# A change to a kernel

A Trainium2 kernel in Tile for eight cores. Each change is traced through the code before it is run; then its result is given, and at the end why.

## The inputs

From the reference program:

~~~python
D_MODEL = 1024
BATCH = 1
SEQ = 512
DEPTH = 1
GRID_W = 64
N_HEADS = 16
HEAD_DIM = D_MODEL // N_HEADS
ATTN_WIDTH = N_HEADS * HEAD_DIM
WIN_ROWS = 8
WIN_COLS = 16
Q_COLS = 16
K_COLS = 32
N_CBLK = GRID_W // Q_COLS
LRU_WIDTH = D_MODEL
LRU_BLOCKS = 16
LRU_BLOCK = LRU_WIDTH // LRU_BLOCKS
LRU_C = 8.0
CONV_W = 4
CONV_LEFT = 2
D_FF = 2816
FFN_RES = 0.5
EPS = 1e-6
IN_WIDTH = 2 * LRU_WIDTH + 3 * ATTN_WIDTH + 2 * D_MODEL
kernel_name = 'hybrid_rglru_natten_macaron_block'
_drawn_inputs = setup_float32
def setup_float32(seed: int = 0) -> dict:
    key = jax.random.key(0)
    ks = jax.random.split(key, 20)
    f32 = jnp.float32
    nrm = lambda k, shape, s: jax.random.normal(k, shape, f32) * s
    u = jax.random.uniform(ks[10], (DEPTH, 2, LRU_WIDTH), f32, minval=0.9, maxval=0.999)
    sg = u ** (1.0 / LRU_C)
    lru_lambda = jnp.log(sg) - jnp.log1p(-sg)
    return {
        'x': jax.random.normal(ks[0], (BATCH, SEQ, D_MODEL), f32),
        'norm_ffn1': 1.0 + nrm(ks[1], (DEPTH, D_MODEL), 0.02),
        'w_ffn1_gu': nrm(ks[2], (DEPTH, D_MODEL, 2 * D_FF), D_MODEL ** -0.5),
        'w_ffn1_down': nrm(ks[3], (DEPTH, D_FF, D_MODEL), D_FF ** -0.5),
        'norm_mix': 1.0 + nrm(ks[4], (DEPTH, D_MODEL), 0.02),
        'w_in': nrm(ks[5], (DEPTH, D_MODEL, IN_WIDTH), D_MODEL ** -0.5),
        'conv_w': nrm(ks[6], (DEPTH, CONV_W, LRU_WIDTH), CONV_W ** -0.5),
        'conv_b': nrm(ks[7], (DEPTH, LRU_WIDTH), 0.01),
        'lru_w_gates': nrm(ks[8], (DEPTH, 2, 2, LRU_BLOCKS, LRU_BLOCK, LRU_BLOCK), LRU_BLOCK ** -0.5),
        'lru_b_gates': nrm(ks[9], (DEPTH, 2, 2, LRU_WIDTH), 0.1),
        'lru_lambda': lru_lambda,
        'q_norm': 1.0 + nrm(ks[11], (DEPTH, HEAD_DIM), 0.02),
        'k_norm': 1.0 + nrm(ks[12], (DEPTH, HEAD_DIM), 0.02),
        'rel_pos_bias': nrm(ks[13], (DEPTH, N_HEADS, 2 * WIN_ROWS - 1, 2 * WIN_COLS - 1), 0.1),
        'w_out': nrm(ks[14], (DEPTH, D_MODEL, D_MODEL), D_MODEL ** -0.5),
        'norm_ffn2': 1.0 + nrm(ks[15], (DEPTH, D_MODEL), 0.02),
        'w_ffn2_gu': nrm(ks[16], (DEPTH, D_MODEL, 2 * D_FF), D_MODEL ** -0.5),
        'w_ffn2_down': nrm(ks[17], (DEPTH, D_FF, D_MODEL), D_FF ** -0.5),
    }
def setup_float32(seed=0):
    import zlib
    import numpy as np
    out = dict(_drawn_inputs(seed))
    spreads = {}
    factors = {'norm_ffn1': 5.866,
     'norm_mix': 6.441,
     'lru_b_gates': 4.611,
     'q_norm': 8.0,
     'k_norm': 8.0,
     'rel_pos_bias': 26.106,
     'norm_ffn2': 24.843,
     'conv_b': 5.657}
    for name, (base, spread) in spreads.items():
        noise = np.random.default_rng([zlib.crc32(name.encode()), seed]).standard_normal(out[name].shape)
        drawn = base * np.exp(spread * noise) if base else spread * noise
        out[name] = __import__('jax').numpy.asarray(drawn.astype(out[name].dtype))
    for name, factor in factors.items():
        out[name] = (out[name] * factor).astype(out[name].dtype)
    return out
def setup_inputs():
    return {k: jnp.asarray(v).astype(jnp.bfloat16) for k, v in setup_float32(0).items()}
~~~

## The kernel

This version passes the check below. Parts that the changes do not touch are left out, as marked.

~~~python
import concourse.bass as bass
import concourse.tile as tile
from concourse import mybir
_AX = ("core_a", "core_b", "hbm")
S = 512
D = 1024
FF = 2816
FFC = FF // 8
NH = 2
W = S // NH
CA = 254
MT = [128, 128, 96]
MO = [0, 128, 256]
EPS = 1e-6
LN4 = 1.3862943611198906
GELU_C = 0.7978845608028654
BF = mybir.dt.bfloat16
F32 = mybir.dt.float32
I32 = mybir.dt.int32
ALU = mybir.AluOpType
AF = mybir.ActivationFunctionType
AX = mybir.AxisListType
ET = mybir.EngineType
SET_RSQ = "abs_reciprocal_sqrt_and_small"
SET_SILU = "silu_and_others"
SET_EXP = "exp_and_others"
SET_LN = "natural_log_exp_and_others"
KS = [0, 8, 24, 32]
KIND = [0, 1, 1, 2]
G_XR, G_GR, G_Q, G_K, G_V, G_GA, G_GB = range(7)
def input_shard_spec() -> dict[str, tuple]:
    return {
        "w_ffn1_down": (None, _AX, None),
        "norm_mix": (None, _AX),
        "conv_w": (None, None, _AX),
        "conv_b": (None, _AX),
        "lru_w_gates": (None, None, None, _AX, None, None),
        "lru_b_gates": (None, None, None, _AX),
        "lru_lambda": (None, None, _AX),
        "rel_pos_bias": (None, _AX, None, None),
        "w_out": (None, None, _AX),
        "norm_ffn2": (None, _AX),
        "w_ffn2_down": (None, _AX, None),
    }
def nat(ap, h):
    return ap.rearrange("p (r h c) -> p h r c", h=NH, c=64 // NH)[:, h]
def rc(ap):
    return ap.rearrange("p (r c) -> p r c", c=64 // NH)
def r64(ap):
    return ap.rearrange("p (r c) -> p r c", c=64)
def kernel(tc: tile.TileContext, ins: dict, outs: list) -> None:
# ... lines 52 to 60 left out
    ):
        spool = tc.sbuf_pool(name="start", bufs=1)
        sp = spool.__enter__()
        def mm(dt=F32):
            return pp.tile([128, 512], dt, name="mm", tag="mm", bufs=6)
        def tpt():
            return pp.tile([128, 8, 128], BF, name="tp", tag="tp", bufs=2)
        def tpf():
            return pp.tile([128, 512], F32, name="tpf", tag="tp", bufs=2)
        recv1 = [cp.tile([128, 8, W], BF, name=f"recv1_{h}") for h in range(NH)]
        x1g = [cp.tile([128, 8, W], BF, name=f"x1g{h}") for h in range(NH)]
        yg = [cp.tile([128, 8, W], BF, name=f"yg{h}") for h in range(NH)]
        x2g = [cp.tile([128, 8, W], BF, name=f"x2g{h}") for h in range(NH)]
        ssc = [cp.tile([128, 8, 2], F32, name=f"ssc{i}") for i in range(4)]
        recv2 = [cp.tile([128, 8, 128], BF, name=f"recv2_{q}") for q in range(4)]
        outg = [cp.tile([128, 8, 128], BF, name=f"outg{q}") for q in range(4)]
        shared = [t[:] for t in recv1 + x1g + yg + x2g + ssc + recv2 + outg]
        xt = [sp.tile([128, D], BF, name=f"xt{i}") for i in range(4)]
        wgu1 = sp.tile([128, 8, 2, FFC], BF, name="wgu1")
        g1r = sp.tile([1, D], BF, name="g1r")
        g1T = cp.tile([128, 8], F32, name="g1T")
        wgu2 = cp.tile([128, 8, 2, FFC], BF, name="wgu2")
        wd1 = cp.tile([128, 3, D], BF, name="wd1")
        wd2 = cp.tile([128, 3, D], BF, name="wd2")
        win = [cp.tile([128, 8, 128], BF, name=f"win{g}") for g in range(7)]
        wo = cp.tile([128, 8, 128], BF, name="wo")
        def load_x(i):
            nc.sync.dma_start(out=xt[i][:], in_=x[0][i * 128 : i * 128 + 128, :])
        def load_gu(wt, src, k0, k1):
            v = src[0].rearrange("(k p) (t f) -> p k t f", p=128, t=2)
            for t in range(2):
                nc.sync.dma_start(
                    out=wt[:, k0:k1, t, :], in_=v[:, k0:k1, t, bass.ds(pid * FFC, FFC)]
                )
        def load_wd(wt, src):
            nc.sync.dma_start(
                out=wt[:, 0:2, :], in_=src[0][0:256, :].rearrange("(t p) c -> p t c", p=128)
            )
            nc.sync.dma_start(out=wt[0:96, 2, :], in_=src[0][256:352, :])
        wiv = ins["w_in"][0].rearrange("(k p) (g f) -> p k g f", p=128, g=7)
        def load_win(g):
            nc.sync.dma_start(out=win[g][:], in_=wiv[:, :, g, bass.ds(pid * 128, 128)])
        def ctile(shape, dt, name):
            return cp.tile(shape, dt, name=name)
# ... lines 105 to 121 left out
        gmix = ctile([128, 1], F32, "gmix")
        gff2 = ctile([128, 1], F32, "gff2")
        hgff2 = ctile([128, 1], F32, "hgff2")
        convb = ctile([128, 1], F32, "convb")
# ... lines 126 to 132 left out
        TB = 265
        tbr = ctile([128, 2, TB], BF, "tbr")
        rp_dr = nc.dram_tensor("rp_scratch", [1024], BF)
        tb_dr = nc.dram_tensor("tb_scratch", [2, 128, TB], BF)
# ... lines 137 to 144 left out
        biasT = ctile([128, 3, 2, 2, 128], BF, "biasT")
        x1 = ctile([128, S], F32, "x1")
        x1s = ctile([128, S], F32, "x1s")
        x2 = ctile([128, S], F32, "x2")
        x1b = [ctile([128, W], BF, f"x1b{h}") for h in range(NH)]
        x2b = [ctile([128, W], BF, f"x2b{h}") for h in range(NH)]
        xT = ctile([128, S], BF, "xT")
        xTg = ctile([128, S], F32, "xTg")
        act = [[[ctile([MT[t], W], BF, f"act{f}_{h}_{t}") for t in range(3)] for h in range(NH)] for f in range(2)]
        part1 = [ctile([128, 8, W], BF, f"part1_{h}") for h in range(NH)]
        hT = [sp.tile([128, 8, W], BF, name=f"hT{h}") for h in range(NH)]
        ms = ctile([128, 4], F32, "ms")
# ... lines 157 to 159 left out
        rstd1b = sp.tile([128, S], F32, name="rstd1b")
        coll = tc.collective(replica_groups=[list(range(8))], shared_outs=shared, sems=len(shared))
        man = tc.manual_schedule(engines={ET.PE, ET.Activation, ET.SP, ET.Pool, ET.DVE})
        with coll as cc, man:
            sems = list(cc.sems)
            def ag(dst, src, repeat=None, rearrange=None):
                sem = sems.pop(0)
                kw = {"repeat": repeat} if repeat else {"rearrange": rearrange}
                inc = cc.remote_dma_broadcast_einops(dst, src, remote_sem=sem, **kw)
                cc.wait_inc(sem, inc, acquire=[dst])
            def pcol(src):
                return src.rearrange("(p o) -> p o", o=1)
            def warm(n, cols=128):
                w_ = mm()
                for i in range(n):
                    nc.tensor.matmul(
                        w_[:, 0:cols], lhsT=onesm[:],
                        rhs=onesm[:].unsqueeze(1).broadcast_to([128, cols // 128, 128]), start=True, stop=True,
                    )
            def gu_load(wt, src, k0, k1):
                load_gu(wt, src, k0, k1)
# ... lines 181 to 219 left out
            with nc.allow_non_contiguous_dma(reason="tiny"):
# ... lines 221 to 239 left out
                nc.gpsimd.dma_start(out=tbr[:], in_=tb_dr[:].rearrange("h p j -> p h j"))
            warm(22)
            gps = mm()
            for k in range(8):
                nc.tensor.matmul(
                    gps[:, k : k + 1], lhsT=g1r[0:1, k * 128 : k * 128 + 128], rhs=onesm[0:1, 0:1], start=True, stop=True
                )
            nc.vector.tensor_copy(out=g1T[:], in_=gps[:, 0:8])
            nc.vector.tensor_scalar(out=lam[:], in0=lam_b[:], scalar1=-1.0, scalar2=None, op0=ALU.mult)
            nc.vector.tensor_tensor(out=la[:], in0=lam[:], in1=lam_b[:], op=ALU.min)
            nc.scalar.activation(out=la[:], in_=la[:], func=AF.Exp)
            nc.scalar.activation(out=la[:], in_=la[:], func=AF.Ln, bias=1.0)
            nc.scalar.preload_act_table_set(SET_RSQ)
            def x_t(i, split):
                h, j = i // 2, i % 2
                tp = tpt()
                for k in range(8):
                    nc.tensor.transpose(tp[:, k, :], xt[i][:, k * 128 : k * 128 + 128], idn[:])
                sl = slice(j * 128, j * 128 + 128)
                nc.vector.tensor_tensor(
                    out=hT[h][:, 0:split, sl], in0=tp[:, 0:split, :],
                    in1=g1T[:, 0:split].unsqueeze(2).broadcast_to([128, split, 128]), op=ALU.mult,
                )
                for k in range(split, 8):
                    nc.scalar.activation(out=hT[h][:, k, sl], in_=tp[:, k, :], func=AF.Copy, scale=g1T[:, k : k + 1])
            def x_sq(i):
                sqj = sp.tile([128, D], BF, name="sqj", bufs=1)
                nc.scalar.activation(out=sqj[:], in_=xt[i][:], func=AF.Square, accum_out=ms[:, i : i + 1])
            def x_rs(h):
                sl = slice(2 * h, 2 * h + 2)
                nc.scalar.activation(
                    out=rs1[:, sl], in_=ms[:, sl], func=AF.Abs_reciprocal_sqrt, scale=1.0 / D, bias=epsq[:]
                )
            def x_bc(h):
                p_ = mm()
                for j in range(2):
                    i = 2 * h + j
                    nc.tensor.matmul(
                        p_[:, j * 128 : j * 128 + 128], lhsT=rs1[:, i : i + 1].broadcast_to([128, 128]), rhs=idf[:],
                        start=True, stop=True,
                    )
                nc.scalar.copy(out=rstd1b[:, h * W : h * W + W], in_=p_[:, 0:W])
            def gu_mm(pt_, wt, rhs, k, t, u):
                m = MT[t]
                nc.tensor.matmul(
                    pt_[:m, 0:W], lhsT=wt[:, k, u, MO[t] : MO[t] + m], rhs=rhs[:, k, :], start=(k == 0), stop=(k == 7)
                )
            def gu_evac(f, h, t, pg, pu, r_, pool=False):
                m = MT[t]
                sg = wp.tile([m, W], F32, name="sg")
                uu = wp.tile([m, W], F32, name="uu")
                nc.vector.tensor_tensor(out=sg[:], in0=pg[:m, 0:W], in1=r_[:m], op=ALU.mult)
                nc.scalar.activation(out=sg[:], in_=sg[:], func=AF.Silu)
                nc.vector.scalar_tensor_tensor(
                    out=uu[:], in0=pu[:m, 0:W], scalar=0.5, in1=r_[:m], op0=ALU.mult, op1=ALU.mult
                )
                (nc.gpsimd if pool else nc.vector).tensor_tensor(
                    out=act[f][h][t][:], in0=sg[:], in1=uu[:], op=ALU.mult
                )
            def gu(f, h, t, wt, rhs, r_, pool=False):
                pg, pu = mm(), mm()
                for u, p_ in ((0, pg), (1, pu)):
                    for k in range(8):
                        gu_mm(p_, wt, rhs, k, t, u)
                gu_evac(f, h, t, pg, pu, r_, pool)
            def mask_consts():
                nc.vector.tensor_scalar(out=pi[:], in0=pi[:], scalar1=15, scalar2=None, op0=ALU.bitwise_and)
                nc.vector.tensor_copy(out=qq[:], in_=pi[:])
                nc.vector.tensor_copy(out=kk[:], in_=kki[:])
                nc.vector.tensor_scalar(out=lo[:, 0:1], in0=qq[:], scalar1=-8.0, scalar2=0.0, op0=ALU.add, op1=ALU.max)
                nc.vector.tensor_copy(out=lo[:, 1:2], in_=qq[:])
                nc.vector.tensor_scalar(out=lo[:, 2:3], in0=qq[:], scalar1=8.0, scalar2=16.0, op0=ALU.add, op1=ALU.min)
                for j in range(3):
                    nc.vector.tensor_scalar(out=msk[:, j, :], in0=kk[:], scalar1=lo[:, j : j + 1], scalar2=None, op0=ALU.subtract)
                nc.vector.tensor_scalar(out=pen[:], in0=msk[:], scalar1=0.0, scalar2=-1e30, op0=ALU.is_lt, op1=ALU.mult)
                nc.vector.tensor_scalar(out=msk[:], in0=msk[:], scalar1=16.0, scalar2=-1e30, op0=ALU.is_ge, op1=ALU.mult)
                nc.vector.tensor_tensor(out=pen[:], in0=pen[:], in1=msk[:], op=ALU.add)
# ... lines 317 to 324 left out
            mask_consts()
            warm(8)
            P6 = [[mm() for u in range(2)] for t in range(3)]
            def gu0(k0, k1):
                for k in range(k0, k1):
                    for t in range(3):
                        for u in range(2):
                            gu_mm(P6[t][u], wgu1, hT[0], k, t, u)
# ... lines 333 to 338 left out
            for h in range(2):
                p_ = tpf()
                for j in range(2):
                    i = 2 * h + j
                    nc.tensor.matmul(
                        p_[:, j * 128 : j * 128 + 128], lhsT=rs1[:, i : i + 1].broadcast_to([128, 128]), rhs=idf[:],
                        start=True, stop=True,
                    )
                nc.scalar.copy(out=rstd1b[:, h * W : h * W + W], in_=p_[:, 0:W])
            rb = [rstd1b[:, h * W : h * W + W] for h in range(NH)]
            for t in range(3):
                gu_evac(0, 0, t, *P6[t], rb[0])
            def down1(h, s2s, last):
                for s2 in s2s:
# ... lines 353 to 361 left out
                    if s2 % 2 == 0:
                        nc.scalar.copy(out=dst, in_=p_[:])
                    else:
                        nc.vector.tensor_copy(out=dst, in_=p_[:])
                if last:
                    ag(recv1[h][:], part1[h][:], rearrange="R p S c -> S p R c")
            def x1_sq(h):
                sq = wp.tile([128, W], BF, name="sq")
                nc.scalar.activation(out=sq[:], in_=x1[:, h * W : h * W + W], func=AF.Square)
                return sq
            def sum1(h):
                sl = slice(h * W, h * W + W)
                p_ = mm()
                for r in range(8):
                    nc.tensor.matmul(p_[:, 0:W], lhsT=idn[:], rhs=recv1[h][:, r, :], start=(r == 0), stop=(r == 7))
                nc.vector.scalar_tensor_tensor(
                    out=x1b[h][:], in0=p_[:, 0:W], scalar=gmix[:], in1=xTg[:, sl], op0=ALU.mult, op1=ALU.add
                )
                ag(x1g[h][:], x1b[h][:], repeat="R p c -> S p R c")
                nc.vector.tensor_tensor(out=x1[:, sl], in0=p_[:, 0:W], in1=xT[:, sl], op=ALU.add)
            def ss_col(i, sq, act_=False):
                pss = tpf()
                for j in range(2):
                    nc.tensor.matmul(
                        pss[:, j : j + 1], lhsT=sq[:, j * 128 : j * 128 + 128], rhs=ones_col[:], start=True, stop=True
                    )
                ss = wp.tile([128, 2], F32, name="ssc_s")
                (nc.scalar.copy if act_ else nc.vector.tensor_copy)(out=ss[:], in_=pss[:, 0:2])
                ag(ssc[i][:], ss[:], repeat="R p c -> S p R c")
                return ss
            def rstd_col(i):
                m_ = wp.tile([128, 2], F32, name="msc")
                nc.vector.tensor_reduce(out=m_[:], in_=ssc[i][:].rearrange("p r c -> p c r"), axis=AX.X, op=ALU.add)
                nc.vector.tensor_scalar(out=m_[:], in0=m_[:], scalar1=1.0 / D, scalar2=EPS, op0=ALU.mult, op1=ALU.add)
                q_ = wp.tile([128, 2], F32, name="rsc")
                nc.gpsimd.tensor_tensor(out=q_[:], in0=m_[:], in1=mhalf[:], op=ALU.pow)
                return q_
            def rstd_bc(q_, act_=False):
                p_ = tpf()
                for j in range(2):
                    nc.tensor.matmul(
                        p_[:, j * 128 : j * 128 + 128], lhsT=q_[:, j : j + 1].broadcast_to([128, 128]), rhs=idf[:],
                        start=True, stop=True,
                    )
                r = wp.tile([128, W], F32, name="rstd", bufs=3)
                if act_:
                    nc.scalar.copy(out=r[:], in_=p_[:, 0:W])
                else:
                    nc.vector.tensor_copy(out=r[:], in_=p_[:, 0:W])
                return r
            def bias_pb(hh):
                pb = mm()
                nc.tensor.matmul(pb[:, 0:TB], lhsT=jdn[:], rhs=tbr[:, hh, :], start=True, stop=True)
                pbs = wp.tile([128, TB], BF, name="pbs")
                nc.scalar.copy(out=pbs[:], in_=pb[:, 0:TB])
                return pbs
            def bias_ms(hh, pb, eng):
                for j in range(3):
                    o = 16 - 8 * j
                    eng.tensor_tensor(
                        out=biasM[:, j, hh, :].rearrange("p (g r k) -> p r g k", r=8, g=2),
                        in0=bass.AP(tensor=pb[:].tensor, offset=pb[:, o : o + 1].offset, ap=[list(pb[:].ap[0]), [31, 8], [16, 2], [1, 16]]),
                        in1=pen[:, j, :].rearrange("p (g k) -> p g k", g=2).unsqueeze(1).broadcast_to([128, 8, 2, 16]),
                        op=ALU.add,
                    )
            def bias_tab(hh, eng):
                bias_ms(hh, bias_pb(hh), eng)
            def bias_mm(j):
                tp = tpt()
                for hh in range(2):
                    for g in range(2):
                        nc.tensor.transpose(tp[:, 2 * hh + g, :], biasM[:, j, hh, g * 128 : g * 128 + 128], idn[:])
                return tp
            def bias_cp(j, tp, f=nc.scalar.copy):
                f(out=biasT[:, j].rearrange("p a b c -> p (a b) c"), in_=tp[:, 0:4, :])
            nc.gpsimd.tensor_scalar(out=lam[:], in0=lam[:], scalar1=0.0, scalar2=None, op0=ALU.max)
            nc.gpsimd.tensor_tensor(out=sp4[:], in0=lam[:], in1=la[:], op=ALU.add)
            nc.gpsimd.tensor_scalar(out=sp4[:], in0=sp4[:], scalar1=4.0, scalar2=None, op0=ALU.mult)
            nc.gpsimd.tensor_scalar(
                out=qkn[:, 0:1], in0=qkn_b[:, 0:1], scalar1=0.125, scalar2=None, op0=ALU.mult
            )
            nc.gpsimd.tensor_copy(out=qkn[:, 1:2], in_=qkn_b[:, 1:2])
            nc.gpsimd.tensor_copy(out=gff2[:], in_=gff2_b[:])
            nc.gpsimd.tensor_scalar(out=hgff2[:], in0=gff2[:], scalar1=0.5, scalar2=None, op0=ALU.mult)
            nc.gpsimd.tensor_copy(out=convb[:], in_=convb_b[:])
            nc.gpsimd.tensor_copy(out=convw[:], in_=convw_b[:])
            nc.gpsimd.tensor_scalar(out=hbg[:], in0=bg_b[:], scalar1=0.5, scalar2=None, op0=ALU.mult)
            for k in range(4):
                nc.gpsimd.tensor_scalar(
                    out=dg[:, k, :], in0=idn[:], scalar1=convw[:, k : k + 1], scalar2=None, op0=ALU.mult
                )
            gu(0, 1, 0, wgu1, hT[1], rb[1])
            gu(0, 1, 1, wgu1, hT[1], rb[1])
            down1(0, range(4), True)
            tp = tpt()
            for i in range(4):
                nc.tensor.transpose(tp[:, i, :], xt[i][:, bass.ds(pid_pe * 128, 128)], idn[:])
            nc.vector.tensor_copy(out=gmix[:], in_=gmix_b[:])
            nc.vector.tensor_copy(out=xT[:], in_=tp[:, 0:4, :].rearrange("p a b -> p (a b)"))
            nc.vector.tensor_scalar(out=xTg[:], in0=xT[:], scalar1=gmix[:], scalar2=None, op0=ALU.mult)
            gu(0, 1, 2, wgu1, hT[1], rb[1])
            nc.scalar.preload_act_table_set(SET_EXP)
# ... lines 464 to 468 left out
            down1(1, range(2), False)
            s0 = ss_col(0, sq_0, True)
            nc.scalar.copy(out=win[G_V][0:1, 0, 0:1], in_=s0[0:1, 0:1])
            load_win(G_V)
            down1(1, range(2, 3), False)
            rc0 = rstd_col(0)
            down1(1, range(3, 4), True)
            bt0 = bias_mm(0)
            bias_cp(0, bt0)
            bt1 = bias_mm(1)
            bias_cp(1, bt1, nc.vector.tensor_copy)
            spool.__exit__(None, None, None)
            mpool = tc.sbuf_pool(name="mix", bufs=1, reuse_waits="tile")
            mp = mpool.__enter__()
            def mtile(name, dt=F32, shape=(128, S)):
                return mp.tile(list(shape), dt, name=name)
            xr = mtile("xr", BF, (128, S + 4))
            gl = mtile("gl")
            gin = mtile("gin")
            tga = mtile("tga")
            tgb = mtile("tgb")
            qz = [mtile(f"qz{hh}", BF) for hh in range(2)]
            kE = mtile("kE", BF)
            kO = mtile("kO", BF, (128, 384))
# ... lines 493 to 501 left out
            yl = hd[0]
            vP = mtile("vP", BF, (128, 7, 2, 65))
            rstd = [None, None]
            def rsqrt(dst, src, scale):
                nc.scalar.activation(out=dst, in_=src, func=AF.Ln, scale=scale, bias=epsq[:])
                nc.scalar.activation(out=dst, in_=dst, func=AF.Exp, scale=-0.5)
            def proj(h, g):
                p_ = mm()
                for k in range(8):
                    nc.tensor.matmul(
                        p_[:, 0:W], lhsT=win[g][:, k, :], rhs=x1g[h][:, k, :], start=(k == 0), stop=(k == 7)
                    )
                return p_
            def evac(h, dst, p_, off=0, eng=None):
                (eng or nc.vector).tensor_tensor(
                    out=dst[:, off + h * W : off + h * W + W], in0=p_[:, 0:W], in1=rstd[h][:], op=ALU.mult
                )
            def r64b(ap):
                return ap.rearrange("p (r b c) -> p b r c", b=4, c=16)
            def bb(ap):
                return ap.rearrange("p (b rc) -> p b rc", b=4)
            def blk(t_, h):
                return t_[:].rearrange("p (b rc) -> p b rc", b=4)[:, :, 64 * h : 64 * h + 64]
            def odd(dst, src, h):
                d = dst[:].rearrange("p (b r c) -> p b r c", r=8, c=16)[:, :, 4 * h : 4 * h + 4]
                e = src[:].rearrange("p (b r c) -> p b r c", r=8, c=16)[:, :, 4 * h : 4 * h + 4]
                nc.gpsimd.tensor_copy(out=d[:, :, :, 0:8], in_=e[:, 0:3, :, 8:16])
                nc.gpsimd.tensor_copy(out=d[:, :, :, 8:16], in_=e[:, 1:4, :, 0:8])
            def evac_v(h, p_):
                nc.vector.tensor_tensor(
                    out=blk(vE, h).rearrange("p b (r c) -> p b r c", c=16), in0=r64b(p_[:, 0:W]), in1=r64b(rstd[h][:]), op=ALU.mult
                )
                odd(vO, vE, h)
            def grp(e, o, j):
                t_ = o if j % 2 else e
                return t_[:, (j // 2) * 128 : (j // 2) * 128 + 128]
            def qk_sq(h, p_):
                qs = wp.tile([128, W], F32, name="qs", bufs=4)
                nc.vector.tensor_tensor(
                    out=qs[:].rearrange("p (b r c) -> p b r c", b=4, c=16), in0=r64b(p_[:, 0:W]), in1=r64b(rstd[h][:]), op=ALU.mult
                )
                q2 = wp.tile([128, W], BF, name="q2", bufs=4)
                nc.scalar.activation(out=q2[:], in_=qs[:], func=AF.Square)
                return qs, q2
            def qk_bd(pq, which, q2):
                nc.tensor.matmul(pq[:, which * W : which * W + W], lhsT=bd1[:], rhs=q2[:], start=True, stop=True)
            def qk_norm(h, qs, ks, rq):
                for dst, p0, p1 in ((qz[0], 0, 64), (qz[1], 64, 128)):
                    nc.vector.scalar_tensor_tensor(
                        out=blk(dst, h)[p0:p1], in0=bb(qs[p0:p1, :]), scalar=qkn[p0:p1, 0:1],
                        in1=bb(rq[p0:p1, 0:W]), op0=ALU.mult, op1=ALU.mult,
                    )
                nc.vector.scalar_tensor_tensor(
                    out=blk(kE, h), in0=bb(ks[:]), scalar=qkn[:, 1:2], in1=bb(rq[:, W : 2 * W]), op0=ALU.mult, op1=ALU.mult,
                )
                odd(kO, kE, h)
            def qk_rs(pq):
                rq = wp.tile([128, 2 * W], F32, name="rq", bufs=2)
                rsqrt(rq[:], pq[:], 1.0 / 64)
                return rq
            CH = [slice(0, CA), slice(CA, S)]
            def conv(c):
                sl = CH[c]
                n = sl.stop - sl.start
                pc = mm()
                for k in range(4):
                    nc.tensor.matmul(
                        pc[:, 0:n], lhsT=dg[:, k, :], rhs=xr[:, sl.start + k : sl.stop + k], start=(k == 0), stop=(k == 3)
                    )
                nc.vector.tensor_scalar(
                    out=xc[:, sl], in0=pc[:, 0:n], scalar1=convb[:], scalar2=None, op0=ALU.add
                )
            def gates_mm(c, d):
                sl = CH[c]
                n = sl.stop - sl.start
                r = []
                for g in range(2):
                    pg = mm()
                    nc.tensor.matmul(pg[:, 0:n], lhsT=wgt[:, d, g, :], rhs=xc[:, sl], start=True, stop=True)
                    r.append(pg)
                return r
            def gates_act(c, d, pgs):
                gates_th(c, d, pgs)
                gates_y(c, d)
            def gates_th(c, d, pgs):
                sl = CH[c]
                n = sl.stop - sl.start
                for g, t_ in ((0, tr), (1, ti)):
                    nc.scalar.activation(
                        out=t_[:, d, sl], in_=pgs[g][:, 0:n], func=AF.Tanh, scale=0.5, bias=hbg[:, d, g : g + 1]
                    )
            def gates_y(c, d):
                sl = CH[c]
                nc.vector.tensor_scalar(
                    out=tr[:, d, sl], in0=tr[:, d, sl], scalar1=1.0, scalar2=sp4[:, d : d + 1], op0=ALU.add, op1=ALU.mult
                )
            def lru_a(c):
                sl = CH[c]
                nc.scalar.activation(out=a_[:, :, sl], in_=tr[:, :, sl], func=AF.Exp, scale=-1.0)
                nc.gpsimd.tensor_tensor(out=a2[:, :, sl], in0=a_[:, :, sl], in1=a_[:, :, sl], op=ALU.mult)
                nc.scalar.activation(out=th[:, :, sl], in_=tr[:, :, sl], func=AF.Tanh)
            def lru_c(c):
                sl = CH[c]
                n = sl.stop - sl.start
                nc.vector.scalar_tensor_tensor(
                    out=ti[:, :, sl], in0=ti[:, :, sl], scalar=1.0,
                    in1=xc[:, sl].unsqueeze(1).broadcast_to([128, 2, n]), op0=ALU.add, op1=ALU.mult,
                )
            def lru_w(c):
                sl = CH[c]
                nc.vector.scalar_tensor_tensor(
                    out=a2[:, :, sl], in0=a2[:, :, sl], scalar=1.0, in1=th[:, :, sl], op0=ALU.add, op1=ALU.mult
                )
            def lru_s1(c, d=slice(0, 2)):
                nc.scalar.activation(out=a2[:, d, CH[c]], in_=a2[:, d, CH[c]], func=AF.Ln, bias=tiny[:])
            def lru_s2(c, d=slice(0, 2)):
                nc.scalar.activation(out=a2[:, d, CH[c]], in_=a2[:, d, CH[c]], func=AF.Exp, scale=0.5, bias=nln4[:])
            def lru_b(c, eng, d=slice(0, 2)):
                sl = CH[c]
                eng.tensor_tensor(out=ti[:, d, sl], in0=a2[:, d, sl], in1=ti[:, d, sl], op=ALU.mult)
            def scan(d, c=None):
                kw = dict(op0=ALU.mult, op1=ALU.add)
                if d == 0:
                    sl = CH[c]
                    nc.vector.tensor_tensor_scan(
                        out=hd[0][:, sl], data0=a_[:, 0, sl], data1=ti[:, 0, sl],
                        initial=0.0 if c == 0 else hd[0][:, CA - 1 : CA], **kw
                    )
                else:
                    nc.vector.tensor_tensor_scan(
                        out=hd[1][:, ::-1], data0=a_[:, 1][:, ::-1], data1=ti[:, 1][:, ::-1], initial=0.0, **kw
                    )
            def hs(h):
                return slice(h * W, h * W + W)
            def gelu_a(h):
                sl = hs(h)
                nc.scalar.activation(out=gin[:, sl], in_=gl[:, sl], func=AF.Square, scale=0.044715 ** 0.5)
                nc.vector.scalar_tensor_tensor(
                    out=gin[:, sl], in0=gin[:, sl], scalar=1.0, in1=gl[:, sl], op0=ALU.add, op1=ALU.mult
                )
            def gelu_b(h, part=3):
                sl = hs(h)
                if part & 1:
                    nc.scalar.activation(out=gin[:, sl], in_=gin[:, sl], func=AF.Tanh, scale=GELU_C)
                if part & 4:
                    nc.gpsimd.tensor_tensor(out=gin[:, sl], in0=gin[:, sl], in1=gl[:, sl], op=ALU.mult)
                    nc.gpsimd.tensor_tensor(out=gl[:, sl], in0=gin[:, sl], in1=gl[:, sl], op=ALU.add)
                if part & 2:
                    nc.vector.scalar_tensor_tensor(
                        out=gl[:, sl], in0=gin[:, sl], scalar=1.0, in1=gl[:, sl], op0=ALU.add, op1=ALU.mult
                    )
            def gg(h):
                sl = hs(h)
                nc.gpsimd.tensor_tensor(out=tga[:, sl], in0=tga[:, sl], in1=gl[:, sl], op=ALU.mult)
                nc.gpsimd.tensor_tensor(out=gl[:, sl], in0=tga[:, sl], in1=gl[:, sl], op=ALU.add)
            def gtanh(t_, h):
                sl = hs(h)
                nc.scalar.activation(out=t_[:, sl], in_=t_[:, sl], func=AF.Tanh, scale=0.5)
            yb = [cp.tile([128, W], BF, name=f"yb{h}") for h in range(NH)]
            i2 = idn[:].unsqueeze(1).broadcast_to([128, 2, 128])
            def att_s(b):
                kd, j0 = KIND[b], KS[b] // 8
                kt = kO if j0 % 2 else kE
                ps = mm()
                nc.tensor.matmul(ps[:], lhsT=idn[:], rhs=biasM[:, kd].rearrange("p a b -> p (a b)"), start=True, stop=False)
                for hh in range(2):
                    nc.tensor.matmul(
                        ps[:, hh * 256 : hh * 256 + 256],
                        lhsT=qz[hh][:, b * 128 : b * 128 + 128], rhs=kt[:, (j0 // 2) * 128 : (j0 // 2) * 128 + 256],
                        start=False, stop=(hh == 1),
                    )
                return ps
            def att_m(ps):
                nm = wp.tile([128, 2], BF, name="nm", bufs=4)
                nc.vector.tensor_reduce(
                    out=nm[:], in_=ps[:].rearrange("p (a k) -> p a k", a=2), axis=AX.X, op=ALU.max, negate=True
                )
                return nm
            def att_p(b, nm):
                kd, j0 = KIND[b], KS[b] // 8
                pT_ = mm()
                nc.tensor.matmul(
                    pT_[:], lhsT=idn[:], rhs=biasT[:, kd].rearrange("p a b c -> p (a b c)"), start=True, stop=False
                )
                for hh in range(2):
                    for g in range(2):
                        o = (hh * 2 + g) * 128
                        nc.tensor.matmul(
                            pT_[:, o : o + 128], lhsT=grp(kE, kO, j0 + 2 * g),
                            rhs=qz[hh][:, b * 128 : b * 128 + 128], start=False, stop=False,
                        )
                for hh in range(2):
                    nc.tensor.matmul(
                        pT_[:, hh * 256 : hh * 256 + 256].rearrange("p (g q) -> p g q", g=2),
                        lhsT=nm[:, hh : hh + 1].broadcast_to([128, 128]), rhs=i2, start=False, stop=(hh == 1),
                    )
                pe = wp.tile([128, 4, 128], BF, name="pe", bufs=4)
                nc.scalar.activation(out=pe[:].rearrange("p a b -> p (a b)"), in_=pT_[:], func=AF.Exp)
                return pe
            def att_o(b, pe):
                k0 = KS[b]
                po = mm()
                for hh in range(2):
                    for g in range(2):
                        nc.tensor.matmul(
                            po[:, hh * 65 : hh * 65 + 65], lhsT=pe[:, hh * 2 + g, :], rhs=vP[:, k0 // 8 + 2 * g, hh, :],
                            start=(g == 0), stop=(g == 1),
                        )
                return po
            def att_r(po):
                rsm = wp.tile([128, 2], F32, name="rsm", bufs=4)
                nc.vector.reciprocal(out=rsm[:].unsqueeze(2), in_=po[:, 0:130].rearrange("p (a d) -> p a d", a=2)[:, :, 64:65])
                return rsm
            def att_n(po, rsm):
                pov = po[:, 0:130].rearrange("p (a d) -> p a d", a=2)
                on = wp.tile([128, 2, 64], BF, name="on", bufs=4)
                for hh in range(2):
                    nc.scalar.activation(out=on[:, hh], in_=pov[:, hh, 0:64], func=AF.Copy, scale=rsm[:, hh : hh + 1])
                return on
            def att_t(on):
                tp = tpt()
                nc.tensor.transpose(tp[:, 0, :], on[:].rearrange("p a d -> p (a d)"), idn[:])
                return tp
            ya = [mtile(f"ya{h}", F32, (128, W)) for h in range(NH)]
            def att_y(b, tp):
                c0 = 16 * b
                r16 = lambda ap: ap.rearrange("p (r c) -> p r c", c=16)
                nc.vector.scalar_tensor_tensor(
                    out=rc(ya[b // 2][:])[:, :, 16 * (b % 2) : 16 * (b % 2) + 16],
                    in0=r64(tgb[:])[:, :, c0 : c0 + 16], scalar=1.0, in1=r16(tp[:, 0, :]), op0=ALU.add, op1=ALU.mult
                )
            def att_f(h):
                nc.vector.tensor_tensor(out=rc(yb[h][:]), in0=rc(ya[h][:]), in1=nat(yl[:], h), op=ALU.add)
            def yl_of(h, eng):
                v = lambda t_: nat(t_[:], h)
                eng.tensor_tensor(out=v(hd[0]), in0=v(hd[0]), in1=v(hd[1]), op=ALU.add)
                eng.tensor_tensor(out=v(yl), in0=v(hd[0]), in1=v(gl), op=ALU.mult)
            nc.gpsimd.memset(xr[:, 0:2], 0.0)
            nc.gpsimd.memset(xr[:, S + 2 : S + 4], 0.0)
            nc.gpsimd.memset(qz[0][64:128, :], 0.0)
            nc.gpsimd.memset(qz[1][0:64, :], 0.0)
            nc.gpsimd.memset(vP[:, :, :, 64:65], 1.0)
            p_xr0 = proj(0, G_XR)
            rstd[0] = rstd_bc(rc0, True)
            evac(0, xr, p_xr0, 2)
            p_q0 = proj(0, G_Q)
            qs0, q20 = qk_sq(0, p_q0)
            bt2 = bias_mm(2)
            bias_cp(2, bt2, nc.vector.tensor_copy)
            conv(0)
            sum1(1)
            g00 = gates_mm(0, 0)
            g01 = gates_mm(0, 1)
            gates_th(0, 0, g00)
            sq_1 = x1_sq(1)
            p_k0 = proj(0, G_K)
            s1 = ss_col(1, sq_1, True)
            gates_th(0, 1, g01)
            gates_y(0, 0)
            ks0, k20 = qk_sq(0, p_k0)
            gates_y(0, 1)
            p_gr0 = proj(0, G_GR)
            rc1 = rstd_col(1)
            lru_a(0)
            evac(0, gl, p_gr0)
            p_ga0 = proj(0, G_GA)
            evac(0, tga, p_ga0)
            gelu_a(0)
            gtanh(tga, 0)
            gelu_b(0, 1)
            p_gb0 = proj(0, G_GB)
            evac(0, tgb, p_gb0)
            rstd[1] = rstd_bc(rc1)
            nc.vector.tensor_copy(out=wo[0:1, 0, 0:1], in_=rstd[1][0:1, 0:1])
            nc.sync.dma_start(out=wo[:], in_=ins["w_out"][0].rearrange("(k p) c -> p k c", p=128))
            load_gu(wgu2, ins["w_ffn2_gu"], 0, 4)
            load_gu(wgu2, ins["w_ffn2_gu"], 4, 8)
            load_wd(wd2, ins["w_ffn2_down"])
            lru_w(0)
            gtanh(tgb, 0)
            pq0 = tpf()
            qk_bd(pq0, 0, q20)
            qk_bd(pq0, 1, k20)
            p_xr1 = proj(1, G_XR)
            p_q1 = proj(1, G_Q)
            nc.scalar.preload_act_table_set(SET_LN)
            rq0 = qk_rs(pq0)
            gelu_b(0, 2)
            lru_c(0)
            evac(1, xr, p_xr1, 2)
            lru_s1(0)
            qs1, q21 = qk_sq(1, p_q1)
            p_k1 = proj(1, G_K)
            lru_s2(0)
            ks1, k21 = qk_sq(1, p_k1)
            lru_b(0, nc.gpsimd)
            conv(1)
            qk_norm(0, qs0, ks0, rq0)
            pq1 = tpf()
            qk_bd(pq1, 0, q21)
            qk_bd(pq1, 1, k21)
            p_v0 = proj(0, G_V)
            rq1 = qk_rs(pq1)
            nc.scalar.preload_act_table_set(SET_EXP)
            evac_v(0, p_v0)
            scan(0, 0)
            g10 = gates_mm(1, 0)
            g11 = gates_mm(1, 1)
            p_gr1 = proj(1, G_GR)
            evac(1, gl, p_gr1)
            qk_norm(1, qs1, ks1, rq1)
            gates_act(1, 0, g10)
            gates_act(1, 1, g11)
            p_v1 = proj(1, G_V)
            lru_a(1)
            lru_c(1)
            evac_v(1, p_v1)
            p_ga1 = proj(1, G_GA)
            evac(1, tga, p_ga1)
            gelu_a(1)
            ps0 = att_s(0)
            p_gb1 = proj(1, G_GB)
            gtanh(tga, 1)
            evac(1, tgb, p_gb1)
            gelu_b(1, 1)
            gtanh(tgb, 1)
            nc.scalar.preload_act_table_set(SET_LN)
            lru_w(1)
            gelu_b(1, 4)
            nm0 = att_m(ps0)
            ps1 = att_s(1)
            gg(0)
            gg(1)
            nm1 = att_m(ps1)
            tpv = tpt()
            for j in range(7):
                nc.tensor.transpose(tpv[:, j, :], grp(vE, vO, j), idn[:])
            pe0 = att_p(0, nm0)
            ps2 = att_s(2)
            ps3 = att_s(3)
            pe1 = att_p(1, nm1)
            lru_s1(1, 1)
            lru_s2(1, 1)
            lru_s1(1, 0)
            lru_s2(1, 0)
            nc.scalar.copy(
                out=vP[:, :, :, 0:64], in_=tpv[:, 0:7, :].rearrange("p j (a d) -> p j a d", a=2)
            )
            po0 = att_o(0, pe0)
            lru_b(1, nc.vector, 1)
            rs0 = att_r(po0)
            on0 = att_n(po0, rs0)
            po1 = att_o(1, pe1)
            scan(1)
            rs1_ = att_r(po1)
            on1 = att_n(po1, rs1_)
            lru_b(1, nc.vector, 0)
            scan(0, 1)
            tp0 = att_t(on0)
            tp1 = att_t(on1)
            yl_of(0, nc.vector)
            yl_of(1, nc.gpsimd)
            att_y(0, tp0)
            att_y(1, tp1)
            att_f(0)
            ag(yg[0][:], yb[0][:], repeat="R p c -> S p R c")
            nm2 = att_m(ps2)
            warm(4)
            pe2 = att_p(2, nm2)
            nm3 = att_m(ps3)
            pe3 = att_p(3, nm3)
            po2 = att_o(2, pe2)
            rs2 = att_r(po2)
            on2 = att_n(po2, rs2)
            po3 = att_o(3, pe3)
            rs3 = att_r(po3)
            warm(6)
            on3 = att_n(po3, rs3)
            tp2 = att_t(on2)
            tp3 = att_t(on3)
            att_y(2, tp2)
            att_y(3, tp3)
            att_f(1)
            ag(yg[1][:], yb[1][:], repeat="R p c -> S p R c")
            warm(8)
            nc.scalar.preload_act_table_set(SET_SILU)
            nc.vector.tensor_scalar(out=x1s[:], in0=x1[:], scalar1=gff2[:], scalar2=None, op0=ALU.mult)
            sqs = []
            for h in range(NH):
                sl = hs(h)
                p2 = mm()
                for k in range(8):
                    nc.tensor.matmul(p2[:, 0:W], lhsT=wo[:, k, :], rhs=yg[h][:, k, :], start=(k == 0), stop=(k == 7))
                if h == 1:
                    ss_col(2, sqs[0], True)
                nc.vector.scalar_tensor_tensor(
                    out=rc(x2b[h][:]), in0=rc(p2[:, 0:W]), scalar=hgff2[:], in1=nat(x1s[:], h), op0=ALU.mult, op1=ALU.add
                )
                ag(x2g[h][:], x2b[h][:], repeat="R p c -> S p R c")
                nc.vector.scalar_tensor_tensor(
                    out=rc(x2[:, sl]), in0=rc(p2[:, 0:W]), scalar=0.5, in1=nat(x1[:], h), op0=ALU.mult, op1=ALU.add
                )
                sq = wp.tile([128, W], BF, name="sq")
                nc.scalar.activation(out=sq[:], in_=x2[:, sl], func=AF.Square)
                sqs.append(sq)
                if h == 0:
                    warm(10)
            x2r = cp.tile([128, S], BF, name="x2r")
            nc.gpsimd.tensor_copy(out=x2r[:], in_=x2[:])
            def gu2_mm(h, t):
                pg, pu = mm(), mm()
                for u, p_ in ((0, pg), (1, pu)):
                    for k in range(8):
                        gu_mm(p_, wgu2, x2g[h], k, t, u)
                return pg, pu
            def down2(h, j):
                q = 2 * h + j
                part2 = cp.tile([128, 8, 128], BF, name=f"part2_{q}")
                for fh in range(2):
                    p_ = mm()
                    for t in range(3):
                        nc.tensor.matmul(
                            p_[:], lhsT=act[1][h][t][:, j * 128 : j * 128 + 128],
                            rhs=wd2[: MT[t], t, fh * 512 : fh * 512 + 512], start=(t == 0), stop=(t == 2),
                        )
                    dst = part2[:, fh * 4 : fh * 4 + 4, :].rearrange("p s f -> p (s f)")
                    if fh == 0:
                        nc.scalar.copy(out=dst, in_=p_[:])
                    else:
                        nc.vector.tensor_copy(out=dst, in_=p_[:])
                ag(recv2[q][:], part2[:], rearrange="R p S f -> S p R f")
            ov = out[0].rearrange("(g r h c) d -> h g r c d", g=2, h=NH, c=64 // NH)
            def sum2(q):
                h, j = q // 2, q % 2
                po = mm()
                c0 = h * W + j * 128
                nc.tensor.matmul(po[:, 0:128], lhsT=x2r[:, c0 : c0 + 128], rhs=idn[:], start=True, stop=False)
                for r in range(8):
                    nc.tensor.matmul(po[:, 0:128], lhsT=idn[:], rhs=recv2[q][:, r, :], start=False, stop=(r == 7))
                ob = cp.tile([128, 128], BF, name=f"ob{q}")
                nc.vector.tensor_copy(out=ob[:], in_=po[:, 0:128])
                ag(outg[q][:], ob[:], repeat="R p f -> S p R f")
            def store(q):
                h, j = q // 2, q % 2
                for r in range(4):
                    eng = (nc.sync, nc.scalar)[r % 2]
                    eng.dma_start(out=ov[h, j, r], in_=outg[q][32 * r : 32 * r + 32].rearrange("p b c -> p (b c)"))
            P20 = gu2_mm(0, 0)
            ss_col(3, sqs[1], True)
            rc_ = rstd_col(2)
            P21 = gu2_mm(0, 1)
            r0 = rstd_bc(rc_, True)
            rc_ = rstd_col(3)
            gu_evac(1, 0, 0, *P20, r0[:])
            P22 = gu2_mm(0, 2)
            r1 = rstd_bc(rc_, True)
            gu_evac(1, 0, 1, *P21, r0[:])
            gu_evac(1, 0, 2, *P22, r0[:])
            gu(1, 1, 0, wgu2, x2g[1], r1[:])
            down2(0, 0)
            down2(0, 1)
            gu(1, 1, 1, wgu2, x2g[1], r1[:])
            gu(1, 1, 2, wgu2, x2g[1], r1[:])
            sum2(0)
            sum2(1)
            down2(1, 0)
            down2(1, 1)
            store(0)
            store(1)
            sum2(2)
            sum2(3)
            store(2)
            store(3)
            mpool.__exit__(None, None, None)
~~~

## The check

Each version is built for the chip and then run in the instruction-level simulator with its race detector on. The run must end, and the outputs must be finite and agree with the reference within bounds. A version can fail by a data race, a semaphore race, a deadlock, NaN or inf, wrong values, a read of memory that it has not written, or a refusal by the build. The simulator fills memory that was never written with NaN and refuses most reads of bytes that still belong to an earlier tile. Tile gives a tile its slot at its first write; tiles of one tag take their slots in the order in which the code first writes them, while other ready work may be reordered; a deadlock over slots is found when the kernel is built.

## Change 1, to the kernel above

~~~diff
--- before.py
+++ after.py
@@ -736,11 +736,7 @@
                 v = lambda t_: nat(t_[:], h)
                 eng.tensor_tensor(out=v(hd[0]), in0=v(hd[0]), in1=v(hd[1]), op=ALU.add)
                 eng.tensor_tensor(out=v(yl), in0=v(hd[0]), in1=v(gl), op=ALU.mult)
-            nc.gpsimd.memset(xr[:, 0:2], 0.0)
-            nc.gpsimd.memset(xr[:, S + 2 : S + 4], 0.0)
-            nc.gpsimd.memset(qz[0][64:128, :], 0.0)
-            nc.gpsimd.memset(qz[1][0:64, :], 0.0)
-            nc.gpsimd.memset(vP[:, :, :, 64:65], 1.0)
+            rc0 = rstd_col(0)
             p_xr0 = proj(0, G_XR)
             rstd[0] = rstd_bc(rc0, True)
             evac(0, xr, p_xr0, 2)
@@ -808,8 +804,8 @@
             g10 = gates_mm(1, 0)
             g11 = gates_mm(1, 1)
             p_gr1 = proj(1, G_GR)
+            qk_norm(1, qs1, ks1, rq1)
             evac(1, gl, p_gr1)
-            qk_norm(1, qs1, ks1, rq1)
             gates_act(1, 0, g10)
             gates_act(1, 1, g11)
             p_v1 = proj(1, G_V)
@@ -833,30 +829,33 @@
             gg(0)
             gg(1)
             nm1 = att_m(ps1)
+            ps2 = att_s(2)
+            ps3 = att_s(3)
+            lru_s1(1, 1)
+            lru_s2(1, 1)
+            lru_s1(1, 0)
+            lru_s2(1, 0)
             tpv = tpt()
             for j in range(7):
                 nc.tensor.transpose(tpv[:, j, :], grp(vE, vO, j), idn[:])
             pe0 = att_p(0, nm0)
-            ps2 = att_s(2)
-            ps3 = att_s(3)
-            pe1 = att_p(1, nm1)
-            lru_s1(1, 1)
-            lru_s2(1, 1)
-            lru_s1(1, 0)
-            lru_s2(1, 0)
             nc.scalar.copy(
                 out=vP[:, :, :, 0:64], in_=tpv[:, 0:7, :].rearrange("p j (a d) -> p j a d", a=2)
             )
+            pe1 = att_p(1, nm1)
+            nm2 = att_m(ps2)
+            lru_b(1, nc.vector, 1)
+            scan(1)
+            pe2 = att_p(2, nm2)
             po0 = att_o(0, pe0)
-            lru_b(1, nc.vector, 1)
+            po1 = att_o(1, pe1)
+            lru_b(1, nc.vector, 0)
             rs0 = att_r(po0)
+            rs1_ = att_r(po1)
             on0 = att_n(po0, rs0)
-            po1 = att_o(1, pe1)
-            scan(1)
-            rs1_ = att_r(po1)
             on1 = att_n(po1, rs1_)
-            lru_b(1, nc.vector, 0)
             scan(0, 1)
+            warm(4)
             tp0 = att_t(on0)
             tp1 = att_t(on1)
             yl_of(0, nc.vector)
@@ -865,35 +864,29 @@
             att_y(1, tp1)
             att_f(0)
             ag(yg[0][:], yb[0][:], repeat="R p c -> S p R c")
-            nm2 = att_m(ps2)
-            warm(4)
-            pe2 = att_p(2, nm2)
+            nc.vector.tensor_scalar(out=x1s[:], in0=x1[:], scalar1=gff2[:], scalar2=None, op0=ALU.mult)
             nm3 = att_m(ps3)
-            pe3 = att_p(3, nm3)
             po2 = att_o(2, pe2)
             rs2 = att_r(po2)
             on2 = att_n(po2, rs2)
+            pe3 = att_p(3, nm3)
+            warm(12)
+            tp2 = att_t(on2)
+            att_y(2, tp2)
             po3 = att_o(3, pe3)
             rs3 = att_r(po3)
-            warm(6)
             on3 = att_n(po3, rs3)
-            tp2 = att_t(on2)
             tp3 = att_t(on3)
-            att_y(2, tp2)
             att_y(3, tp3)
             att_f(1)
             ag(yg[1][:], yb[1][:], repeat="R p c -> S p R c")
-            warm(8)
+            warm(6)
             nc.scalar.preload_act_table_set(SET_SILU)
-            nc.vector.tensor_scalar(out=x1s[:], in0=x1[:], scalar1=gff2[:], scalar2=None, op0=ALU.mult)
-            sqs = []
-            for h in range(NH):
+            def outp(h):
                 sl = hs(h)
                 p2 = mm()
                 for k in range(8):
                     nc.tensor.matmul(p2[:, 0:W], lhsT=wo[:, k, :], rhs=yg[h][:, k, :], start=(k == 0), stop=(k == 7))
-                if h == 1:
-                    ss_col(2, sqs[0], True)
                 nc.vector.scalar_tensor_tensor(
                     out=rc(x2b[h][:]), in0=rc(p2[:, 0:W]), scalar=hgff2[:], in1=nat(x1s[:], h), op0=ALU.mult, op1=ALU.add
                 )
@@ -903,11 +896,12 @@
                 )
                 sq = wp.tile([128, W], BF, name="sq")
                 nc.scalar.activation(out=sq[:], in_=x2[:, sl], func=AF.Square)
-                sqs.append(sq)
-                if h == 0:
-                    warm(10)
+                return sq
+            sq_2 = outp(0)
+            warm(6)
+            ss_col(2, sq_2, True)
+            warm(6)
             x2r = cp.tile([128, S], BF, name="x2r")
-            nc.gpsimd.tensor_copy(out=x2r[:], in_=x2[:])
             def gu2_mm(h, t):
                 pg, pu = mm(), mm()
                 for u, p_ in ((0, pg), (1, pu)):
@@ -947,15 +941,17 @@
                     eng = (nc.sync, nc.scalar)[r % 2]
                     eng.dma_start(out=ov[h, j, r], in_=outg[q][32 * r : 32 * r + 32].rearrange("p b c -> p (b c)"))
             P20 = gu2_mm(0, 0)
-            ss_col(3, sqs[1], True)
-            rc_ = rstd_col(2)
+            rc2_ = rstd_col(2)
+            sq_3 = outp(1)
+            ss_col(3, sq_3, True)
+            r0 = rstd_bc(rc2_, True)
             P21 = gu2_mm(0, 1)
-            r0 = rstd_bc(rc_, True)
-            rc_ = rstd_col(3)
             gu_evac(1, 0, 0, *P20, r0[:])
+            rc3_ = rstd_col(3)
+            nc.scalar.copy(out=x2r[:], in_=x2[:])
             P22 = gu2_mm(0, 2)
-            r1 = rstd_bc(rc_, True)
             gu_evac(1, 0, 1, *P21, r0[:])
+            r1 = rstd_bc(rc3_)
             gu_evac(1, 0, 2, *P22, r0[:])
             gu(1, 1, 0, wgu2, x2g[1], r1[:])
             down2(0, 0)
~~~

### Trace

1. The diff, in order.
 - Five `nc.gpsimd.memset` lines go (`xr[:, 0:2]`, `xr[:, S + 2 : S + 4]`, two half-tiles of `qz`, the `64:65` column of `vP`), and a second `rc0 = rstd_col(0)` takes their place.
 - `qk_norm(1, ...)` moves above `evac(1, gl, p_gr1)`.
 - In the attention part, `ps2`, `ps3` and the `lru_s1`/`lru_s2` calls move above `tpv`. `pe1` moves below the `vP` copy, `nm2` and `pe2` come earlier, and `scan(1)`, `po1` and a `warm(4)` are regrouped.
 - `x1s` moves up; `pe3`, `tp2` and `att_y(2, tp2)` move; the `warm` counts change.
 - The output loop becomes `outp(h)`. `ss_col(2, ...)` runs between two `warm(6)`, and the `x2r` copy leaves Pool.
 - `outp(1)` runs after `P20`, `rc_` splits into `rc2_` and `rc3_`, and `x2r` is written by `nc.scalar.copy`.

2. The second `rstd_col(0)`. It reads `ssc[0]`, which `ss_col(0, sq_0, True)` gathered earlier with `acquire=[dst]`, and takes new `msc` and `rsc` tiles. DVE reduces and scales, then Pool raises to `mhalf` from SBUF to SBUF, which is legal for Pool. `rstd_bc(rc0, True)` then reads the new tile. The first `rc0` has no reader left, so it only repeats work. The value is the same.

3. Who writes the two left columns of `xr` now? The tile is `mtile("xr", BF, (128, S + 4))`, 516 columns.
 - Its printed writers are `evac(0, xr, p_xr0, 2)`, columns 2 to 257, and `evac(1, xr, p_xr1, 2)`, columns 258 to 513. Columns 0, 1, 514 and 515 had only the removed memsets.
 - `conv(0)` has `CH[0] = slice(0, 254)` and reads `rhs=xr[:, sl.start + k : sl.stop + k]`: k=0 reads columns 0 to 253, k=1 reads 1 to 254, k=2 reads 2 to 255, k=3 reads 3 to 256. The first two trips include columns that nobody writes.
 - `conv(1)` covers 254 to 511: k=2 reads 256 to 513, k=3 reads 257 to 514. Column 514 is unwritten as well.
 The diff adds no other writer. Lines 493 to 501, which follow the `kO` definition, are left out, but they are unchanged and the earlier version needed these memsets after them.

4. What lies in those bytes? `mpool` is opened after `spool.__exit__`, with `reuse_waits="tile"`. The start pool held, among others, `xt`, `wgu1`, `hT`, `rstd1b` and `sqj`, all written, so a `mix` tile can cover their bytes. The exact address of `xr` cannot be formed from the printed lines. If the pad columns lie over an old start tile, the read is of bytes that still belong to it. If they lie elsewhere, it is a read of bytes never written, filled with NaN. In both cases it is a read of memory that this tile never had written, reached at the first matmul of `conv(0)`. No schedule avoids it, since no instruction remains that could come first.

5. The same question for `qz`. `qk_norm` writes `blk(dst, h)[p0:p1]` with `(qz[0], 0, 64)` and `(qz[1], 64, 128)`. Partitions 64 to 127 of `qz[0]` and 0 to 63 of `qz[1]` have no writer left. `att_s(0)` uses `lhsT=qz[hh][:, b * 128 : b * 128 + 128]` over all 128 partitions, so the contraction takes in the unwritten half. This is a second fault of the same kind, later than `conv(0)`.

6. `vP` column 64. The only remaining write is `vP[:, :, :, 0:64]`. `att_o` reads `vP[:, k0 // 8 + 2 * g, hh, :]`, 65 columns, and `att_r` takes the reciprocal of output column 64, the softmax sum. It is a third unwritten read, later still.

7. The `qk_norm(1)`/`evac(1, gl, ...)` swap: the first writes `qz`, `kE` and, through Pool, `kO`; the second writes `gl` from `p_gr1`. They share only `rstd`-derived inputs, so the order on DVE is free.

8. PSUM slots of tag `mm`, six of them. From `ps0` the new order of first writes is ps0, p_gb1, ps1, ps2, ps3, pT0, pT1, pT2, po0, po1, the `warm(4)` tile. The reader of `ps3`, `nm3 = att_m(ps3)`, follows `att_f(0)` on DVE, and `att_y(0, tp0)` waits for PE transposes behind `warm(4)`. Does `warm(4)` need the slot of `ps3`? Under strict rotation, five tiles after `ps3` fill the other slots (pT0, then pT1, pT2, po0, po1 over ps0, p_gb1, ps1, ps2), and the next in turn is the `ps3` slot, which would close a cycle. However, slots come from the free pool. `pT0`, `pT1` and `pT2` are released by the `att_p` exponentials on ScalarE, which do not depend on `warm(4)`, so a free slot exists. The cycle is possible only under a rotation that the printed lines do not show.

9. Tag `tp` has two slots: `tpv` is released by the `vP` copy, `tp0` and `tp1` by `att_y(0)` and `att_y(1)`, and `tp2` follows them. In the tail, `P20` (2), `p2` of `outp(1)`, `P21` (2) and `P22` (2) make seven `mm` tiles. The seventh can take the slot of `p2` once its two DVE readers are done. Besides `p2` itself, those read only `x1s`, `x1` and `hgff2`, so it resolves.

10. Moved reads: `x1s` is written right after `ag(yg[0]...)`, before `outp(0)` reads it. `x2r` is copied by ScalarE after both `outp` calls have written `x2`, and `sum2` reads it later. The `ag` calls pop `sems` in the order ssc2, x2g1, ssc3 after x2g0. Each call waits on the semaphore that it popped, so the shift pairs up. ScalarE is a legal SBUF writer.

11. Weighing. The missing `xr` pad is certain on every schedule and is met in `conv(0)`, ahead of `qz` and `vP`. The slot cycle of step 8 is only possible, though the build would find it first. The simulator should refuse the pad read, or NaN should follow from it. As the bytes are unwritten and the `mix` pool sits over old start tiles, the forecast is a read of unwritten or foreign bytes, with NaN in an output the next likely form.

Verdict before the run: it reads memory that it has not written, or goes out of bounds (chance of passing: 3 in 100).

### Result

The version read memory that it had not written, or went out of bounds.

~~~text
concourse.bass_interp.WorkerFailure: Worker process crashed during simulation: 1 (exit code 1), 2 (exit code 1), 3 (exit code 1), 4 (exit code 1), 5 (exit code 1), 6 (exit code 1), 7 (exit code 1)
Worker 1 raised RuntimeError: Attempt to read data for sbuf tensor xr_694 (id: 134) accessed memory that's potentially conflicting with
- xt0_130 (line 78, id: 26)
(The other workers' errors are in this exception's `raised`, and on stderr.)
~~~

## Trying a fix

Steps 3 and 4 found it. Worker 1 stops on a read of xr_694 (id 134), whose bytes may still belong to xt0_130 (id 26): the pad columns have lost their memsets. Steps 5 and 6 name the same slip in qz and vP, so all five return.

~~~diff
--- before.py
+++ after.py
@@ -737,4 +737,9 @@
                 eng.tensor_tensor(out=v(hd[0]), in0=v(hd[0]), in1=v(hd[1]), op=ALU.add)
                 eng.tensor_tensor(out=v(yl), in0=v(hd[0]), in1=v(gl), op=ALU.mult)
+            nc.gpsimd.memset(xr[:, 0:2], 0.0)
+            nc.gpsimd.memset(xr[:, S + 2 : S + 4], 0.0)
+            nc.gpsimd.memset(qz[0][64:128, :], 0.0)
+            nc.gpsimd.memset(qz[1][0:64, :], 0.0)
+            nc.gpsimd.memset(vP[:, :, :, 64:65], 1.0)
             rc0 = rstd_col(0)
             p_xr0 = proj(0, G_XR)
~~~

The memsets again precede every read of the xr pads, the idle halves of qz and column 64 of vP. They take no PSUM slot, and the failing version had already been built and reached simulation, so the mm order of step 8 is not a deadlock. The second rstd_col(0) stays, and its pow now follows the memsets on Pool without a cycle. What remains is a race or wrong value in the reordered tail that the early stop hid; none shows in the printed lines. Chance of passing: 88 in 100.

The patched version passed the check.

The run confirms that the patched version builds and passes the check; it was not run on a chip. The patch cures the fault by giving the pads, the idle halves and the sums column their values again. It gives up the change's removal of the five memsets and keeps the rest. The `qz` and `vP` lines were not tested alone, so no run proves them separately. One of the two `rc0 = rstd_col(0)` lines is spare and could go.

## Why change 1 failed

The rule comes from the check's own text: most reads of bytes that still belong to an earlier tile are refused, and a version also fails by a read of memory that it never wrote, which the simulator fills with NaN. Before the change, the memsets gave every such column and partition a value ahead of its first reader. The message names the tiles but not the instruction. `conv(0)`, the first printed reader of `xr`, is likely the one, as `conv(1)` comes much later.

A chip would be harmed too, by the code alone: the matmul would take in stale bytes of an old start tile as padding, and the attention would use unwritten halves of `qz` and an unwritten sums column in `vP` (not run).

The trace in hindsight. Step 3 decided it, by listing the columns that each `evac` writes against those that each `conv` trip reads.

Step 10 needs one correction: an `ag` call does not itself wait, since `cc.wait_inc` only announces the count and later accesses of the buffer in `acquire=` wait for it. Nor did the pops shift, as the earlier order was also x2g0, ssc2, x2g1, ssc3.

Step 3 sets aside left-out lines by inference; the message agrees. Step 4 left open whether the bytes were foreign or never written: the message points to the old tile `xt0`. The faults of steps 5 and 6 (`qz`, `vP`) lay behind the first and never showed in a run; the patched version has neither, since their memsets are back. Step 8's slot cycle is settled as well: the patched version keeps that order and builds.

To carry over. When a diff removes memsets, list for each tile the columns and partitions that the remaining writers cover and compare them with what every later instruction reads, pads and idle halves included.
